# A change to a kernel

A Trainium2 kernel in raw Bass. Each change is traced through the code before it is run; then its result is given, and at the end why.

## The inputs

From the reference program:

~~~python
D_MODEL = 2048
BATCH = 1
SEQ = 256
DEPTH = 2
PLE_DIM = 256
POOL_EXPAND = 2
E_POOL = POOL_EXPAND * D_MODEL
POOL_WINDOWS = (2, 4, 8, 16)
N_POOL_GROUPS = len(POOL_WINDOWS)
G_POOL = E_POOL // N_POOL_GROUPS
N_HEADS = D_MODEL // 128
Q_RANK = 512
KV_RANK = 512
NOPE_DIM = 128
ROPE_DIM = 64
V_DIM = 128
QK_DIM = NOPE_DIM + ROPE_DIM
E_MLA = N_HEADS * V_DIM
ROPE_THETA = 10000.0
Q_BLOCK = 128
SM_SCALE = QK_DIM ** -0.5
NEG_INF = -1e30
EPS = 1e-6
N_POOL_LAYERS = (DEPTH + 1) // 2
N_MLA_LAYERS = DEPTH // 2
MLA_IN_DIM = Q_RANK + KV_RANK + ROPE_DIM + E_MLA
DEPTH_2 = 1
MEM_LEN = 256
HEAD_DIM = 64
A_WIDTH = 3 * D_MODEL // 8
A_HEADS = A_WIDTH // HEAD_DIM
A_PATTERNS = ((128, 1), (512, 4), (2048, 16))
B_WIDTH = D_MODEL // 4
B_HEADS = B_WIDTH // HEAD_DIM
BLOCK_Q = 128
C_HEADS = 4
C_VW = 3 * D_MODEL // 8
C_DV = C_VW // C_HEADS
C_DK = C_DV // 2
C_KW = C_HEADS * C_DK
C_GATE_RANK = 16
C_GATE_TAU = 16.0
C_CHUNK = 64
MIX_WIDTH = A_WIDTH + B_WIDTH + C_VW
def setup_inputs(seed=0):
    out = dict(first_inputs(seed))
    for name, value in second_inputs(seed + 1).items():
        if name != "x":
            out[name + "_2"] = value
    return out
def setup_inputs(seed=0):
    import zlib
    import numpy as np
    out = dict(_drawn_inputs(seed))
    spreads = {}
    factors = {'pool_scale': 2.949,
     'mla_q_norm': 4.87,
     'mla_kv_norm': 3.716,
     'ple_norm': 8.0,
     'mem_norm_2': 8.0,
     'f_bias_2': 64.0,
     'c_gate_b_2': 7.554,
     'c_norm_2': 5.779,
     'norm_cross_2': 8.0,
     'conv_b_2': 38.233,
     'norm_ffn_2': 8.0}
    for name, (base, spread) in spreads.items():
        noise = np.random.default_rng([zlib.crc32(name.encode()), seed]).standard_normal(out[name].shape)
        drawn = base * np.exp(spread * noise) if base else spread * noise
        out[name] = __import__('jax').numpy.asarray(drawn.astype(out[name].dtype))
    for name, factor in factors.items():
        out[name] = (out[name] * factor).astype(out[name].dtype)
    return out
~~~

## The kernel

This version passes the check below. Parts that the changes do not touch are left out, as marked.

~~~python
import math
from collections import defaultdict
from contextlib import ExitStack, contextmanager
import numpy as np
import concourse.bass as bass
from concourse import mybir
F32, F32R, I32 = mybir.dt.float32, mybir.dt.float32r, mybir.dt.int32
ACT = mybir.ActivationFunctionType
ALU = mybir.AluOpType
AXX = mybir.AxisListType.X
D = 2048
T = 256
KT = D // 128
NCH = D // 512
# ... lines 15 to 35 left out
MIN_W = (Q_RANK + KV_RANK + ROPE + D) // 7
ZW = 480
Z_COLS = [(c * ZW, min(ZW, Z_W - c * ZW)) for c in range(13)]
Z_ORDER = [12, 8, 9, 10, 11, 0, 1, 2, 3, 4, 5, 6, 7]
HYB_HEADS = A_H + B_H
HYB_UNITS = [3, 3] + [2] * 13 + [0] * (HYB_HEADS + 3 - 15)
OUT_ORDER = [0, 1, 2, 5, 6, 7, 3, 4]
OUT_UNITS = [(0, g) for g in OUT_ORDER[:7]] + [(1, g) for g in OUT_ORDER[:3]] + [(0, OUT_ORDER[7])] + [(1, g) for g in OUT_ORDER[3:]]
assert Z_FL == 8 * ZW and 12 * ZW <= Z_W - 16
# ... lines 45 to 51 stand in the diff
POOL_QUADS = [20, 24, 28]
P0, P1, P2, P3 = ([("plain", c, (k, k + 1)) for k in range(0, 20, 2)] for c in range(NCH))
PQ = [[("quad", n, k)] for n, k in enumerate(POOL_QUADS)]
POOL_OUT = [P0[:9] + P1[:1] + PQ[0] + P1[1:4] + PQ[1] + P1[4:7] + PQ[2] + P1[7:] + P0[9:],
            P2[:4] + PQ[0] + P2[4:7] + PQ[1] + P2[7:9] + P3[:1] + PQ[2] + P2[9:] + P3[1:]]
# ... lines 57 to 64 stand in the diff
DOWN_Y_STEPS = {6: 3, 7: 4, 11: 5, 13: 6, 17: 7, 22: 8}
DOWN_Y = [(0, 8), (8, 16), (16, 24), (24, 28), "sums", (28, 32), (32, 36), (36, 40), (40, 43)]
MLA_OUT_QUADS = [8, 12]
M2, M3 = ([("plain", c, (k, k + 1)) for k in range(0, 8, 2)] for c in (2, 3))
MQ = [[("quad", n, k)] for n, k in enumerate(MLA_OUT_QUADS)]
MLA_OUT = [[], M2[:3] + MQ[0] + M3[:2] + MQ[1] + M2[3:] + M3[2:]]
def quad_tables(first_unit, pairs, before):
# ... lines 72 to 74 left out
    for p, steps in enumerate(pairs):
        for kind, c, kts in steps:
            if kind == "plain":
# ... lines 78 to 89 left out
SINCE_POOL_OUT = 3 * 2 * len(POOL_QUADS)
POOL_LOADS, POOL_RELEASED, POOL_QUADS_END, POOL_PLAIN_END = quad_tables(UNITS_END["pool"], POOL_OUT, 0)
SINCE_MLA_OUT = SINCE_POOL_OUT + 3 * len(MLA_OUT_QUADS)
MLA_OUT_PAIR = UNITS_END["heads"] + 16
MLA_OUT_LOADS, MLA_OUT_RELEASED, MLA_OUT_QUADS_END, MLA_OUT_PLAIN_END = quad_tables(MLA_OUT_PAIR, MLA_OUT, SINCE_POOL_OUT)
DOWN_LOADS, DOWN_RELEASED, DOWN_QUADS_END, DOWN_PLAIN_END = quad_tables(UNITS_END["up"], DOWN, SINCE_MLA_OUT)
RELEASED = list(range(UNITS_END["pool"])) + POOL_RELEASED
RELEASED += range(UNITS_END["pool_out"] + SINCE_POOL_OUT, MLA_OUT_PAIR + SINCE_POOL_OUT)
RELEASED += MLA_OUT_RELEASED
# ... lines 99 to 105 stand in the diff
               ("k", 3), ("v", 3), ("gate", 6)]
BEFORE_HEADS = 3
HEAD_UNITS = {c: UNITS_END["uq"] + sum(8 if kind == "gate" else 2 for kind, _ in HEAD_CHUNKS[:n + 1]) for n, c in enumerate(HEAD_CHUNKS)}
STEP_UNITS = [3, 3] + [2, 3] * 6 + [0] * 4
OUT_STEPS = [0] * 14 + [2, 1, 1, 1]
FIRST_TURN = 11
AFTER_GATES = 14
assert sum(STEP_UNITS) == 36 and len(STEP_UNITS) == len(OUT_STEPS) == HEADS + 2
# ... lines 114 to 122 left out
def laid_out(inputs):
# ... lines 124 to 126 left out
    for _, name, row in GAINS:
# ... lines 128 to 131 left out
    def parted(w, *parts):
        return np.ascontiguousarray(np.concatenate([w[:, :, p].reshape(w.shape[0], -1) for p in parts], 1)[None])
    x_columns = [columns[0], features(np.asarray(inputs["x"])[0]).reshape(128, KT * T)]
    return {"x_features": np.ascontiguousarray(np.concatenate(x_columns, 1)), "mem_features": features(np.asarray(inputs["mem_2"])[0]),
            "mla_w_uq": parted(uq, slice(NOPE, None), slice(0, NOPE)), "mla_w_ukv": parted(ukv, slice(0, NOPE), slice(NOPE, None)),
# ... lines 137 to 171 left out
class Tally:
# ... lines 173 to 177 left out
    def add(self, name, k=1):
# ... lines 179 to 181 left out
    def slot(self, k=0):
        return (self.n.get("unit", 0) + self.n.get("more", 0) + k) % RING
    @contextmanager
    def loop(self, reg, turns, **per):
# ... lines 186 to 189 left out
        assert got == {k: v for k, v in per.items() if v}, f"loop counts {got}, said {per}"
# ... lines 191 to 193 left out
def units_of(nkt, width=512):
    per = 1024 // width if width < 256 else 2
    return [tuple(range(k, min(k + per, nkt))) for k in range(0, nkt, per)]
def build(nc, a, out):
# ... lines 198 to 200 left out
    def S(name):
        if name not in sems:
            sems[name] = ctx.enter_context(nc.semaphore(name))
        return sems[name]
    base = (nc.sbuf_base + 63) // 64 * 64
    limit = nc.sbuf_usable_end
    def at(name, off, shape, dt=F32):
        size = int(np.prod(shape[1:])) * 4
        assert base + off + size <= limit, (name, base + off + size - limit)
# ... lines 210 to 216 left out
    w_hi = fixed("w_hi", [128, RING, 1024], F32R)
    w_lo = fixed("w_lo", [128, RING, 1024], F32R)
# ... lines 219 to 222 left out
    junk = fixed("junk", [128, 512])
    sums = fixed("square_sums", [128, 16, 2, 4])
    ms = fixed("mean_square", [128, 16, 2])
# ... lines 226 to 248 left out
    part = arena("lo_part", 118784, [128, 4, T])
    yh = arena("pool_y_hi", 0, [128, 32, T], F32R)
    yl = arena("pool_y_lo", 32768, [128, 32, T], F32R)
# ... lines 252 to 292 left out
    HQH = [arena(f"hybrid_q_k_split{m}", MIX0 + 12416 + 3072 * m, [128, 2 * T], F32R) for m in range(2)]
    HQL = [arena(f"hybrid_q_lo{m}", MIX0 + 14464 + 3072 * m, [128, T], F32R) for m in range(2)]
# ... lines 295 to 353 left out
    class Paired:
# ... lines 355 to 363 left out
        def bank(self, c, tt):
            return ps[:, (4 * (c // 2) if self.both else 0) + 2 * self.set_of(c) + tt, :]
        def quad_banks(self, p):
            return [ps[:, (4 * (1 - p) if self.both else 4) + n, :] for n in range(4)]
# ... lines 368 to 379 left out
    down = Paired("down", fy, fyh, fyl, DOWN_Y, fsums, fsums_hi, fsums_lo, DOWN_QUADS, DOWN, DOWN_LOADS,
# ... lines 381 to 385 left out
    ps = ctx.enter_context(nc.psum_tensor("ps", [128, 8, 512], F32))[:]
# ... lines 387 to 410 left out
    X_PIECES = [0, 2, 4, 8, 12, 16]
# ... lines 412 to 419 left out
    def products(eng, linear, more=0):
        eng.wait_ge(S("w_used"), UNITS_END[linear] + RING + more + since(linear))
# ... lines 422 to 451 left out
    def _(sp):
        t = Tally()
        def unit(src, kts, width):
            slot = t.n.get("unit", 0) % RAW
            sp.wait_ge(S("w_lo"), t.product(1))
# ... lines 457 to 462 left out
        def chunk(w, nkt, col, width=512):
# ... lines 464 to 467 left out
        def x_piece(n):
            cols = slice(KT + X_PIECES[n] * T if n else 0, KT + X_PIECES[n + 1] * T)
# ... lines 470 to 478 left out
        for c, u in FIRST_UNITS:
            if (c, u) in X_BEFORE:
                x_piece(X_BEFORE[c, u])
            if u == 0:
                cols = slice(c * 512, c * 512 + 512)
# ... lines 484 to 495 left out
        def paired(x, w):
            for kts, c in x.loads:
                u = t.n["unit"]
                sp.wait_ge(S("w_lo"), RAW + RELEASED[u - RAW] + 1)
                sp.dma_start(raw[:, u % RAW, 0:512 * len(kts)].rearrange("p (k n) -> p k n", n=512),
                             w[:, kts[0]:kts[-1] + 1, c * 512:c * 512 + 512]).then_inc(S(f"raw_full{u % RAW}"), 16)
                t.add("unit")
            t.add("more", 3 * len(x.quads) * (2 if x.both else 1))
# ... lines 504 to 546 left out
        for tt in range(2):
# ... lines 548 to 552 left out
    def _(pe):
        t = Tally()
        pe.sem_inc(S("w_used"), RING)
# ... lines 556 to 561 left out
        def to_bank(src, f0, tiles=2):
# ... lines 563 to 580 left out
        def chunk(xhi, xlo, nkt, width=512, ready=None):
            for _ in chunk_units(xhi, xlo, nkt, width, ready):
                pass
        def chunk_units(xhi, xlo, nkt, width=512, ready=None, order=None, first=True):
# ... lines 585 to 589 left out
            for kts in units:
                slot = t.slot()
                pe.wait_ge(S("w_lo"), t.product(RAW + 1))
                for n, k in enumerate(kts):
                    if ready:
                        ready(k)
                    wh = w_hi[:, slot, n * width:(n + 1) * width]
                    wl = w_lo[:, slot, n * width:(n + 1) * width]
                    for tt in range(2):
                        tok = slice(tt * 128, tt * 128 + 128)
# ... lines 600 to 603 left out
                last.then_inc(S("w_used"), 1)
# ... lines 605 to 609 left out
        def feature_chunk(xs, nkt, banks, width=512, ready=None):
            for _ in feature_units(xs, nkt, banks, width, ready):
                pass
        def feature_units(xs, nkt, banks, width=512, ready=None, first=True, halved=False):
# ... lines 614 to 616 left out
            for kts in units:
                slot = t.slot()
                if not halved or kts[0]:
                    pe.wait_ge(S("w_lo"), t.product(RAW + 1))
                for n, k in enumerate(kts):
# ... lines 622 to 624 left out
                    if halved and k == 1:
                        pe.wait_ge(S("w_lo"), t.product(RAW + 1))
                    if ready:
                        ready(k)
                    for j in range(width // 128):
                        cols = slice(n * width + j * 128, n * width + j * 128 + 128)
# ... lines 631 to 635 left out
                last.then_inc(S("w_used"), 1)
# ... lines 637 to 641 left out
        def feature_pairs(xhi, xlo, nkt, width=512, ready=None):
            for _ in pair_units(xhi, xlo, nkt, width, ready):
                pass
        def pair_units(xhi, xlo, nkt, width=512, ready=None):
# ... lines 646 to 648 left out
            for kts in units:
                slot = t.slot()
                pe.wait_ge(S("w_lo"), t.product(RAW + 1))
                for n, k in enumerate(kts):
                    if ready:
                        ready(k)
                    for j in range(width // 128):
                        cols = slice(n * width + j * 128, n * width + j * 128 + 128)
                        wh, wl = w_hi[:, slot, cols], w_lo[:, slot, cols]
# ... lines 658 to 661 left out
                last.then_inc(S("w_used"), 1)
# ... lines 663 to 667 left out
        def first_chunk(src, source_ready=None, width=512, banks_ready=None, run=chunk, early=0):
            first = t.n["bank"] - early
# ... lines 670 to 703 left out
        def split_ready(name, before=0):
# ... lines 705 to 719 left out
        def first_chunks():
# ... lines 721 to 724 left out
            two = [feature_units(xhl, KT, 0, ready=tile, halved=True), feature_units(xhl, KT, 1, ready=square_sums, first=False, halved=True)]
            for c, _ in FIRST_UNITS:
                next(two[c])
            for units in two:
                assert next(units, None) is None
            pe.wait_ge(S("x_sum_read"), 1)
        def pool_group(pooled, first=False):
            if first:
# ... lines 733 to 741 left out
        for _ in range(10):
# ... lines 743 to 748 left out
        def times(dst, yh_, yl_, wh, wl, first, final):
            pe.matmul(dst, yh_, wh, start=first, stop=False)
            pe.matmul(dst, yh_, wl, start=False, stop=False)
            return pe.matmul(dst, yl_, wh, start=False, stop=final)
        def paired(x, split, ending=()):
            def pair(p):
# ... lines 755 to 759 left out
                def y_ready(k):
                    if p == 0:
                        piece = [n for n, tiles in enumerate(x.tiles) if tiles != "sums" and tiles[0] <= k < tiles[1]][0]
                        if begins(("y", piece)):
                            pe.wait_ge(S(split), piece + 1)
                def weight_slot(ahead=0):
                    pe.wait_ge(S("w_lo"), t.product(RAW + 1 + ahead))
                    return w_hi[:, t.slot(ahead)], w_lo[:, t.slot(ahead)]
                def plain(c, kts):
                    y_ready(kts[0])
                    wh, wl = weight_slot()
                    for n, k in enumerate(kts):
                        cols = slice(n * 512, n * 512 + 512)
                        for tt in range(2):
                            tok = slice(tt * 128, tt * 128 + 128)
                            last = times(x.bank(c, tt), x.yh[:, k, tok], x.yl[:, k, tok], wh[:, cols], wl[:, cols],
                                         begins((c, tt)), (c, kts) == final[c] and n == len(kts) - 1)
                    last.then_inc(S("w_used"), 1)
                    t.add("unit")
                def block(dst, name, yh_, yl_, final=False):
                    wh, wl = weight_slot()
                    for n in range(2):
                        cols = slice(n * 512, n * 512 + 512)
                        last = times(dst, yh_[:, n], yl_[:, n], wh[:, cols], wl[:, cols], n == 0 and begins(name), final and n == 1)
                    last.then_inc(S("w_used"), 1)
                    t.add("more")
                def quad(q, k):
                    e1, e5, e6, e7 = x.quad_banks(p)
                    c, last = 2 * p, q == len(x.quads) - 1
                    y_ready(k)
                    y1, y2 = slice(k, k + 2), slice(k + 2, k + 4)
                    t0, t1 = slice(0, 128), slice(128, 256)
                    block(e1, "e1", x.yh[:, y1, t0], x.yl[:, y1, t0], last)
                    block(x.bank(c + 1, 0), (c + 1, 0), x.sums_hi[2][:, q], x.sums_lo[:, 2, q])
                    if x.both:
                        block(e5, "e5", x.yh[:, y1, t1], x.yl[:, y1, t1], last)
                    else:
                        block(e5, "e5", x.sums_hi[3][:, q], x.sums_lo[:, 3, q], last)
                    block(e7, "e7", x.sums_hi[0][:, q], x.sums_lo[:, 0, q], last)
                    block(x.bank(c, 0), (c, 0), x.yh[:, y2, t0], x.yl[:, y2, t0])
                    block(e6, "e6", x.sums_hi[1][:, q], x.sums_lo[:, 1, q], last)
                    block(x.bank(c, 1), (c, 1), x.yh[:, y2, t1], x.yl[:, y2, t1])
# ... lines 802 to 816 stand in the diff
                    s = x.set_of(0)
                    pe.wait_ge(S(f"mm_free{s}"), t.at(f"set{s}", 1))
                elif x.both:
                    pe.wait_ge(S("quads_read"), x.pairs_before + 1)
                else:
                    s = x.set_of(2)
                    pe.wait_ge(S(f"mm_free{s}"), t.at(f"set{s}", 1))
                steps = x.steps[p][:-len(ending)] if p == 1 and ending else x.steps[p]
                for kind, c, kts in steps:
# ... lines 826 to 828 left out
                    if kind == "plain":
                        plain(c, kts)
                    else:
                        if c == 0 and not x.both:
                            pe.wait_ge(S(split), len(POOL_Y) + 1)
                        elif c == 0 and p == 0:
                            pe.wait_ge(S(split), x.tiles.index("sums") + 1)
                        quad(c, kts)
                if p == 1 and ending:
                    turned_ending(NCH - 1)
# ... lines 839 to 843 left out
        paired(pool_out, "y_lo")
        pe.wait_ge(S("quads_read"), 2)
        def layer_end(n, ready_ple, last):
            updated = lambda g: pe.wait_ge(S("h_post"), 4 * n + g // 2 + 1)
            for c in range(NCH):
                chunk(ph, pl, 2, ready=ready_ple if c == 0 else None)
                if c == 2:
# ... lines 851 to 853 left out
                    else:
                        pe.wait_ge(S("quads_read"), 3)
# ... lines 856 to 877 left out
        for tt in range(2):
            last = pe.transpose(TB(b)[0:64, tt * 128:tt * 128 + 128], kpe[:, tt, :], ident)
        last.then_inc(S("t_full"), 1)
        for _ in range(3):
# ... lines 882 to 918 left out
        def mla_heads():
            S_BANK, P_BANK, O_BANK = (TB((t.n["bank"] + b) % 4) for b in range(1, 4))
            for i in range(HEADS + 2):
# ... lines 922 to 938 left out
                if i < HEADS:
# ... lines 940 to 944 left out
                    for q, c0, nk in ((1, 128, 256), (0, 0, 128)):
                        tok = slice(q * 128, q * 128 + 128)
# ... lines 947 to 955 left out
        for _ in out_units:
# ... lines 957 to 976 left out
        for u, _ in enumerate(z_units([8])):
# ... lines 978 to 983 left out
        for u, _ in enumerate(z_units([9])):
# ... lines 985 to 995 left out
        def gla_diagonal():
            for tt in range(2):
                tok = slice(tt * 128, tt * 128 + 128)
# ... lines 999 to 1015 left out
        for u, _ in enumerate(z_units([10])):
# ... lines 1017 to 1040 left out
        for u, _ in enumerate(z_units([2])):
# ... lines 1042 to 1056 left out
        for _ in z_units([3]):
# ... lines 1058 to 1092 left out
        def hybrid_heads():
            T_BANK, S_BANK, P_BANK, O_BANK = (TB(b) for b in range(4))
            A0_ = AT["a"]
            out_units = None
            for i in range(HYB_HEADS + 3):
# ... lines 1098 to 1146 left out
                if 1 <= i <= HYB_HEADS:
# ... lines 1148 to 1155 left out
                    if hd < A_H:
                        split, low = HQH[hd % 2], HQL[hd % 2]
                        for q in range(2):
                            dst, tok = S_BANK[:, q * 128:q * 128 + T], slice(q * 128, q * 128 + 128)
# ... lines 1160 to 1182 left out
        chunk(xh, xl, KT, ready=early_turns(h, lambda g: chunk_out(pe, "out2", g // 2), 6))
        first_chunk(h, lambda g: chunk_out(pe, "out2", g // 2), early=6)
        def cross_heads():
            values = chunk_units(xmh, xml, KT, ready=split_ready("mem_split", KT // 2))
            T_BANK, S_BANK, P_BANK, O_BANK = TB(0), (TB(1), TB(2)), (TB(3), TB(0)), (TB(1), TB(2))
# ... lines 1188 to 1222 left out
            evacuated(pe, "cq")
# ... lines 1224 to 1238 left out
            assert next(values, None) is None
# ... lines 1240 to 1246 left out
        first_two = [chunk_units(xh[:, 12:16], xl[:, 12:16], 4, ready=heads_split, first=n == 0) for n in range(2)]
# ... lines 1248 to 1252 left out
        co_out = lambda g: chunk_out(pe, "co", g // 2)
        for u, _ in enumerate(chunk_units(xh[:, 12:16], xl[:, 12:16], 4)):
# ... lines 1255 to 1259 left out
        first_chunk(h, lambda g: chunk_out(pe, "co", g // 2), run=feature_pairs, early=6)
        banks_read(pe, t)
        def rstd_row(k):
            if k == 4:
                pe.wait_ge(S("ffn_diag"), 1)
                chunk_out(pe, "co", 3)
                for tt in range(2):
                    last = pe.matmul(ps[:, 0, tt * 128:tt * 128 + 128], fones, diag[:, tt, :], start=True, stop=True)
                last.then_inc(S("ffn_row"), 1)
        feature_chunk(xhl, KT, 1, ready=rstd_row)
        pe.wait_ge(S("ffn_row_read"), 1)
        with pe.Fori(0, 9) as g, t.loop(g, 9, unit=16, chunk=2, set0=1, set1=1):
            feature_chunk(xhl, KT, 0)
# ... lines 1273 to 1279 stand in the diff
        t = Tally()
        def hi(k):
            for _ in range(k):
                u = t.n.get("unit", 0)
                if t.reg is not None or u < TOTAL_UNITS:
                    slot = u % RAW
                    full = 16 * (u // RAW + 1)
                    act.wait_ge(S(f"raw_full{slot}"), t.reg * (t.per["unit"] * 16 // RAW) + full if t.reg is not None else full)
                    act.wait_ge(S("w_used"), t.product(1))
                    act.activation(w_hi[:, t.slot(), :], raw[:, slot, :], ACT.Copy).then_inc(S("w_hi"), 1)
                t.add("unit")
        def chunk(units):
# ... lines 1292 to 1294 left out
            act.wait_ge(S("w_used"), t.product(RING - LEAD))
# ... lines 1296 to 1311 left out
        def square(src, dst, scale=1.0, width=512):
            if t.n.get("junk"):
                act.wait_ge(S("junk_written"), t.at("junk"))
            act.activation(junk[:, 0:width], src, ACT.Square, scale=scale, accum_out=dst).then_inc(S("junk_written"), 1)
            t.add("junk")
        def group(g, g0=None, src=None, slot=None, features=None):
# ... lines 1318 to 1321 left out
            if src is not None:
                c, tt = g // 2, g % 2
                square(src[:, tt, c * 512:(c + 1) * 512], sums[:, slot, tt, c:c + 1])
# ... lines 1325 to 1338 left out
        def first_chunk(g0=None, src=None, slot=None, features=None, early=0, ready=None, begun=0):
# ... lines 1340 to 1351 left out
            if src is not None:
                act.wait_ge(S("junk_written"), t.at("junk"))
                act.sem_inc(S(f"sums{slot}"), 1)
# ... lines 1355 to 1357 left out
            act.wait_ge(S("w_used"), t.product(RING - LEAD))
# ... lines 1359 to 1361 left out
        def root(slot):
            act.wait_ge(S("mean_square"), slot)
            act.activation(rt[:, slot, :], ms[:, slot, :], ACT.Sqrt).then_inc(S("root"), 1)
# ... lines 1365 to 1381 left out
        act.activation(junk[:, 0:1], onesq[:, 0:1], ACT.Copy)
        def first_hi(k, sem):
            act.activation(xh[:, k, :], xt[:, k, :], ACT.Copy, scale=xg[:, k:k + 1]).then_inc(S(sem), 1)
        def halves_hi(c, between=None):
            act.wait_ge(S(f"raw_first_half{c}"), 16)
            act.activation(w_hi[:, c, 0:512], raw[:, c, 0:512], ACT.Copy).then_inc(S("w_hi_first_half"), 1)
# ... lines 1388 to 1390 left out
            act.activation(w_hi[:, c, 512:1024], raw[:, c, 512:1024], ACT.Copy).then_inc(S("w_hi"), 1)
# ... lines 1392 to 1407 left out
        def lo_part_out(banks, dst=part, nt=4):
            t.add("chunk")
            act.wait_ge(S("w_used"), t.product(RING - LEAD))
            act.wait_ge(S("part_free"), t.at("part", 1))
# ... lines 1412 to 1419 left out
        def y_hi(n):
            k = slice(*POOL_Y[n])
            act.activation(yh[:, k, :], y32[:, k, :], ACT.Copy).then_inc(S("y_hi"), 1)
        def product_hi(src):
            cols = src.shape[-1]
            act.wait_ge(S("w_used"), t.product(1))
            act.activation(w_hi[:, t.slot(), 0:cols], src, ACT.Copy).then_inc(S("w_hi"), 1)
            t.add("more")
        def loaded(n, cols=1024):
# ... lines 1429 to 1483 left out
        act.wait_ge(S("w_used"), RING + UNITS_END["pool"] - 8)
# ... lines 1485 to 1498 left out
        def layer_end(n, slot, next_groups):
            root(slot)
            for c in range(NCH):
                if c:
                    s = chunk(1)
                else:
                    s = t.n["chunk"] % 2
                    t.add("chunk")
                    act.wait_ge(S("w_used"), t.product(RING - LEAD + 1))
# ... lines 1508 to 1520 left out
        def square_mixed(c, linear="pool_out", slot=1):
# ... lines 1522 to 1524 left out
            act.wait_ge(S("junk_written"), t.at("junk"))
            act.sem_inc(S("squared_out"), 1)
        assert t.n["unit"] == UNITS_END["pool"] + 6, t.n
        for n, (kind, _, kts) in enumerate(POOL_OUT[0]):
# ... lines 1529 to 1540 left out
        for n, (kind, _, kts) in enumerate(POOL_OUT[1]):
# ... lines 1542 to 1563 left out
        for tt in range(2):
# ... lines 1565 to 1568 left out
        for tt in range(2):
# ... lines 1570 to 1578 left out
        for tt in range(2):
# ... lines 1580 to 1582 left out
        for tt in range(2):
# ... lines 1584 to 1608 left out
        def head_out(kind, c):
            n = CHUNKS_END["uq"] + HEAD_CHUNKS.index((kind, c))
            act.wait_ge(S("w_used"), RING + HEAD_UNITS[kind, c] + SINCE_POOL_OUT)
# ... lines 1612 to 1639 left out
        def mla_heads():
# ... lines 1641 to 1644 left out
            for i in range(HEADS + 2):
# ... lines 1646 to 1651 left out
                if 1 <= i <= HEADS:
                    hd = i - 1
                    act.wait_ge(S("at_L"), hd + 1)
                    for q, (c0, n) in enumerate(((0, 128), (128, 256))):
                        last = act.activation(MLG[hd % 3][:, c0:c0 + n], MLG[hd % 3][:, c0:c0 + n], ACT.Exp, bias=mnmx[:, hd % 4, q:q + 1],
                                              accum_out=mpsm[:, hd % 4, q:q + 1])
# ... lines 1658 to 1668 left out
        def out_first():
# ... lines 1670 to 1674 left out
            act.wait_ge(S("w_used"), t.product(RING - LEAD))
# ... lines 1676 to 1685 left out
        for n, (kind, _, kts) in enumerate(MLA_OUT[1]):
# ... lines 1687 to 1707 left out
        act.wait_ge(S("junk_written"), t.at("junk"))
# ... lines 1709 to 1769 left out
        for u in range(8):
# ... lines 1771 to 1775 left out
            if u == 3:
                act.wait_ge(S("gla_out_read"), 1)
                for tt in range(2):
                    act.activation(osq[:, tt], oc[:, tt], ACT.Square).then_inc(S("gla_squares"), 1)
# ... lines 1780 to 1792 left out
        def hybrid_heads():
# ... lines 1794 to 1796 left out
            for i in range(HYB_HEADS + 3):
# ... lines 1798 to 1810 left out
                if 2 <= i < HYB_HEADS + 2:
                    hd = i - 2
                    act.wait_ge(S("at_L"), A0_ + hd + 1)
                    for q, (c0, n) in enumerate(((0, 128), (128, 256))):
                        last = act.activation(HLG[hd % 3][:, c0:c0 + n], HLG[hd % 3][:, c0:c0 + n], ACT.Exp, bias=hnmx[:, hd % 4, q:q + 1],
                                              accum_out=hpsm[:, hd % 4, q:q + 1])
# ... lines 1817 to 1836 left out
        for u in range(KT // 2):
            hi(1)
            if u in (1, 4):
                from_bank(ckT[:, u // 4 * 2:u // 4 * 2 + 2, :].rearrange("p h n -> p (h n)"), (slice(0, 128), slice(0, 512)))
# ... lines 1841 to 1845 left out
        def cross_heads():
            S_BANK, P_BANK, O_BANK = (TB(1), TB(2)), (TB(3), TB(0)), (TB(1), TB(2))
# ... lines 1848 to 1850 left out
            def exponentials(hd):
                act.wait_ge(S("cross_max"), hd + 1)
                for q in range(2):
                    last = act.activation(CP[hd][:, q, :], S_BANK[hd % 2][:, q * 256:q * 256 + 256], ACT.Exp, scale=128 ** -0.5,
                                          bias=cnmx[:, hd, q:q + 1], accum_out=cpsm[:, hd, q:q + 1])
# ... lines 1856 to 1899 left out
        with act.Fori(0, 9) as g, t.loop(g, 9, unit=16, chunk=2, conv=1, part=2):
# ... lines 1901 to 1906 left out
        def square_out(c):
            chunk_out(act, "down", c)
            for tt in range(2):
                square(h[:, tt, c * 512:(c + 1) * 512], sums[:, 12, tt, c:c + 1])
            act.wait_ge(S("junk_written"), t.at("junk"))
            act.sem_inc(S("squared_out"), 1)
        def y_hi(n):
            if DOWN_Y[n] == "sums":
# ... lines 1915 to 1918 left out
            else:
                k = slice(*DOWN_Y[n])
# ... lines 1921 to 1937 left out
        assert t.n["unit"] == UNITS_END["up"] + 6, t.n
        for n, (kind, _, kts) in enumerate(DOWN[0]):
# ... lines 1940 to 1943 left out
        for n, (kind, _, kts) in enumerate(DOWN[1]):
            step_hi(kind, kts)
            if n in (23, 26):
                square_out((26 - n) // 3)
            if n == 30:
                square_out(2)
        act.activation(rt[:, 13, :], ms[:, 11, :], ACT.Sqrt)
# ... lines 1951 to 1959 stand in the diff
            for kind, c0 in OUT_PIECES:
                if kind == "gained":
                    act.activation(h[:, tt, c0:c0 + 512], h[:, tt, c0:c0 + 512], ACT.Copy, scale=rstd[:, 12, tt:tt + 1])\
                       .then_inc(S("final_gained_out"), 1)
    @block.vector
    def _(dve):
        t = Tally()
        dve.sem_inc(S("w_lo"), RAW)
# ... lines 1968 to 1977 left out
        def lo(k):
            for _ in range(k):
                u = t.n.get("unit", 0)
                if t.reg is not None or u < TOTAL_UNITS:
                    dve.wait_ge(S("w_hi"), t.product(1))
                    dve.tensor_tensor(w_lo[:, t.slot(), :], raw[:, u % RAW, :], w_hi[:, t.slot(), :].bitcast(F32), ALU.subtract)\
                       .then_inc(S("w_lo"), 1)
                t.add("unit")
        def product_lo(src):
            cols = src.shape[-1]
            dve.wait_ge(S("w_hi"), t.product(1))
            dve.tensor_tensor(w_lo[:, t.slot(), 0:cols], src, w_hi[:, t.slot(), 0:cols].bitcast(F32), ALU.subtract).then_inc(S("w_lo"), 1)
            t.add("more")
        def step_lo(kind, kts):
            u = t.n["unit"]
            if kind == "plain":
# ... lines 1994 to 2014 left out
        def y_sum(x, n, sem, before):
            s3, s2, s4 = (x.sums[:, m] for m in range(3))
# ... lines 2017 to 2027 left out
        def columns_out(x, dst, c):
            dve.wait_ge(S("quads_read"), x.pairs_before + c // 2 + 1)
            dve.wait_ge(S("w_used"), RING + x.plain_end[c])
            for tt in range(2):
                cols = dst[:, tt, c * 512:c * 512 + 512]
                last = dve.tensor_tensor(cols, cols, x.bank(c, tt), ALU.add)
            last.then_inc(S(f"mm_free{x.set_of(c)}"), 1)
        def chunk(units):
# ... lines 2036 to 2038 left out
            dve.wait_ge(S("w_used"), t.product(RING - LEAD))
# ... lines 2040 to 2043 left out
        def xpose_lo(dst, hi_part, nkt, g0=None):
            for g in range(nkt // 2):
                dve.wait_ge(S("x_hi"), t.at("xh", 1))
                b = t.n["bank"] % 4
                if g0 is None:
                    k = slice(2 * g, 2 * g + 2)
# ... lines 2050 to 2059 left out
        def group(g, g0=None, features=None, sem=None):
            k = slice(2 * g, 2 * g + 2)
# ... lines 2062 to 2092 left out
        def mean(slot, width, cols=NCH):
            link(dve.reduce_sum(ms[:, slot, :], sums[:, slot, :, 0:cols], AXX))
            dve.tensor_scalar(ms[:, slot, :], ms[:, slot, :], 1.0 / width, EPS, ALU.mult, ALU.add).then_inc(S("mean_square"), 1)
# ... lines 2096 to 2099 left out
        def norm(slot, width=D):
            dve.wait_ge(S(f"sums{slot}"), 1)
# ... lines 2102 to 2124 left out
        def halves_lo(c, between=None):
# ... lines 2126 to 2130 left out
            dve.wait_ge(S("w_hi"), c + 1)
            dve.tensor_tensor(w_lo[:, c, 512:1024], raw[:, c, 512:1024], w_hi[:, c, 512:1024].bitcast(F32), ALU.subtract)\
               .then_inc(S("w_lo"), 1)
# ... lines 2134 to 2160 left out
        def chunk_sum(dst, banks):
            n = t.n.get("chunk", 0)
            t.add("chunk")
            dve.wait_ge(S("lo_part"), t.at("part", 1))
# ... lines 2165 to 2221 left out
        for g in range(WB):
# ... lines 2223 to 2227 left out
            if g == 0:
# ... lines 2229 to 2235 left out
                dve.tensor_scalar(rrow, ps[:, 0, 0:T], 1.0 / D, EPS, ALU.mult, ALU.add).then_inc(S("x_mean_square"), 1)
# ... lines 2237 to 2290 left out
        def layer_end(n, slot, mixer, *next_groups):
            if n == 0:
                dve.wait_ge(S("squared_out"), NCH)
            else:
                evacuated(dve, mixer)
                dve.wait_ge(S("squared_out"), NCH + 3)
            mean(slot, D)
            inverse(slot)
            def update(c):
                cols = slice(c * 512, c * 512 + 512)
# ... lines 2301 to 2318 left out
            for c in range(NCH):
# ... lines 2320 to 2325 left out
                dve.wait_ge(S("w_used"), t.product(RING - LEAD))
# ... lines 2327 to 2359 left out
        def quads_mixed(p, n, x=pool_out):
            e1, e5, e6, e7 = x.quad_banks(p)
            o1, o2 = ([outt[:, tt, c * 512:c * 512 + 512] for c in (2 * p, 2 * p + 1)] for tt in range(2))
            if n == 0:
                dve.wait_ge(S("w_used"), RING + x.quads_end[p])
# ... lines 2365 to 2372 left out
            else:
                stepped()
                dve.tensor_tensor(o2[1], o1[1], e7, ALU.add).then_inc(S("quads_read"), 1)
        assert t.n["unit"] == UNITS_END["pool"] + 6, t.n
        for n, (kind, _, kts) in enumerate(POOL_OUT[0]):
# ... lines 2378 to 2391 left out
        for n, (kind, _, kts) in enumerate(POOL_OUT[1]):
# ... lines 2393 to 2430 left out
        for tt in range(2):
# ... lines 2432 to 2446 left out
            dve.tensor_tensor(xl[:, k, :], TB(t.n["bank"] % 4).rearrange("p (k n) -> p k n", n=T), xh[:, k, :].bitcast(F32), ALU.subtract)\
               .then_inc(S("out_pair"), 1)
            t.add("xh")
        def mla_heads():
            S_BANK, O_BANK = (TB((t.n["bank"] + b) % 4) for b in (1, 3))
# ... lines 2452 to 2520 left out
        for n, (kind, _, kts) in enumerate(MLA_OUT[1]):
# ... lines 2522 to 2680 left out
        def hybrid_heads():
            T_BANK, S_BANK, O_BANK = TB(0), TB(1), TB(3)
            A0_ = AT["a"]
            dve.wait_ge(S("rel_in"), 64)
            for i in range(HYB_HEADS + 3):
# ... lines 2686 to 2707 left out
                if i < A_H:
                    own, other = (slice(64 * m, 64 * m + 64) for m in (i % 2, 1 - i % 2))
                    split, low = HQH[i % 2], HQL[i % 2]
# ... lines 2711 to 2713 left out
                    dve.tensor_tensor(split[other, T:], T_BANK[own, T:], split[own, T:].bitcast(F32), ALU.subtract).then_inc(S("at_TE"), 1)
# ... lines 2715 to 2743 left out
        def cross_heads():
            S_BANK, O_BANK = (TB(1), TB(2)), (TB(1), TB(2))
# ... lines 2746 to 2790 left out
        for tt in range(2):
# ... lines 2792 to 2822 left out
        def up_sum(dst, banks, nt):
            s = (t.n["chunk"]) % 2
            t.add("chunk")
            dve.wait_ge(S("lo_part"), t.at("part", 1))
# ... lines 2827 to 2837 left out
        def y_lo(n):
            dve.wait_ge(S("fy_hi"), n + 1)
            if DOWN_Y[n] == "sums":
                for m in range(3):
                    last = dve.tensor_tensor(fsums_lo[:, m], fsums[:, m], fsums_hi[m].bitcast(F32), ALU.subtract)
            else:
                k = slice(*DOWN_Y[n])
                last = dve.tensor_tensor(fyl[:, k, :], fy[:, k, :], fyh[:, k, :].bitcast(F32), ALU.subtract)
            last.then_inc(S("fy_lo"), 1)
# ... lines 2847 to 2855 left out
        with dve.Fori(0, 8) as g, t.loop(g, 8, unit=16, chunk=2, chain=7, conv=1, pair=1, part=2):
# ... lines 2857 to 2888 left out
        products(dve, "up")
        y_sum(down, 0, "y_pairs", 11)
        lo(1)
        y_sum(down, 1, "y_pairs", 11)
        lo(1)
        y_sum(down, 2, "y_pairs", 11)
        lo(1)
        y_sum(down, 3, "y_pairs", 11)
        def quads_out(p, n):
            e1, e5, e6, e7 = down.quad_banks(p)
            h1, h2 = ([h[:, tt, c * 512:c * 512 + 512] for c in (2 * p, 2 * p + 1)] for tt in range(2))
            if n == 0:
                dve.wait_ge(S("w_used"), RING + DOWN_QUADS_END[p])
# ... lines 2902 to 2913 left out
            else:
                stepped()
                dve.tensor_tensor(h2[0], h2[0], e7, ALU.add)
                dve.tensor_tensor(h2[1], h2[1], e7, ALU.add).then_inc(S("quads_read"), 1)
        assert t.n["unit"] == UNITS_END["up"] + 6, t.n
        for n, (kind, _, kts) in enumerate(DOWN[0]):
# ... lines 2920 to 2927 left out
        for n, (kind, _, kts) in enumerate(DOWN[1]):
            step_lo(kind, kts)
            if n == 0:
                columns_out(down, h, 1)
            if n == 3:
                columns_out(down, h, 0)
            if 23 <= n <= 23 + 3:
                quads_out(1, n - 23)
            if n == 23 + 4:
                columns_out(down, h, 2)
        t.add("chunk", 3)
        cols = slice(1536, 2048)
        dve.wait_ge(S("final_gain_in"), 16)
# ... lines 2941 to 2963 stand in the diff
        def load(dst, src, sem):
            pool.dma_start(dst, src).then_inc(S(sem), 16)
        def layer_end(n):
            if n == 0:
                products(pool, "pool", 8)
            else:
                heads_done(pool, "a")
            load(pgain, a["post_norm"][n:n + 1, :].broadcast_to([128, D]), "post_gain_in")
            pool.wait_ge(S("post_gain_in"), 16 * (n + 1))
            for m in range(NCH):
# ... lines 2974 to 2976 left out
                else:
                    chunk_out(pool, "mla_out", c)
                    if c >= 1:
                        pool.wait_ge(S("squared_out"), NCH + c)
# ... lines 2981 to 2983 left out
                cols = slice(c * 512, c * 512 + 512)
                for tt in range(2):
                    last = pool.tensor_tensor(outt[:, tt, cols], outt[:, tt, cols], pgain[:, cols], ALU.mult)
# ... lines 2987 to 2996 left out
        for tt in range(2):
# ... lines 2998 to 3022 left out
        for tt in range(2):
# ... lines 3024 to 3035 left out
        products(pool, "up")
        load(fgain, a["norm_final_2"].unsqueeze(0).broadcast_to([128, D]), "final_gain_in")
        pool.wait_ge(S("final_gain_in"), 16)
        for n, c in enumerate((1, 0, 2)):
            pool.wait_ge(S("squared_out"), NCH + 3 + n + 1)
            cols = slice(c * 512, c * 512 + 512)
            for tt in range(2):
                last = pool.tensor_tensor(h[:, tt, cols], h[:, tt, cols], fgain[:, cols], ALU.mult)
# ... lines 3044 to 3049 left out
def kernel(**inputs):
# ... lines 3051 to 3059 left out
    out = nc.dram_tensor("out_0", (1, T, D), F32, kind="ExternalOutput").ap()
# ... lines 3061 to 3063 left out
~~~

## The check

Each version is built for the chip and then run in the instruction-level simulator with its race detector on. The run must end, and the outputs must be finite and agree with the reference within bounds. A version can fail by a data race, a semaphore race, a deadlock, NaN or inf, wrong values, a read of memory that it has not written, or a refusal by the build. The simulator fills memory that was never written with NaN and refuses most reads of bytes that still belong to an earlier tile.

## Change 1, to the kernel above

~~~diff
--- before.py
+++ after.py
@@ -45,7 +45,7 @@
 RAW, RING, LEAD = 8, 4, 3
 LINEARS = [("pool", 160, 24), ("pool_out", 64, 4), ("proj0", 4, 4), ("gate0", 32, 4), ("mla_in", 24, 3), ("uq", 12, 6),
            ("heads", 48, 12), ("mla_out", 32, 4), ("proj1", 4, 4), ("gate1", 32, 4), ("ckv", 8, 1), ("z", 104, 13),
-           ("out2", 32, 4), ("cq", 8, 1), ("cv", 8, 1), ("co", 8, 4), ("up", 176, 22), ("down", 90, 4)]
+           ("out2", 32, 4), ("cq", 8, 1), ("cv", 8, 1), ("co", 8, 4), ("up", 176, 22), ("down", 88, 4)]
 UNITS_END = {n: sum(u for _, u, _ in LINEARS[:k + 1]) for k, (n, _, _) in enumerate(LINEARS)}
 CHUNKS_END = {n: sum(c for _, _, c in LINEARS[:k + 1]) for k, (n, _, _) in enumerate(LINEARS)}
 TOTAL_UNITS = UNITS_END["down"]
@@ -57,8 +57,8 @@
 POOL_Y = [(0, 4), (4, 8), (8, 12), (12, 20), (20, 24), "sums", (24, 28), (28, 32)]
 DOWN_QUADS = [24, 28, 32, 36]
 DOWN_WHOLE = [tuple(range(k, min(k + 2, FKT))) for k in (*range(0, 24, 2), 40, 42)]
-DOWN_ENDING = DOWN_WHOLE[:11] + [(k,) for k in (22, 23, 40, 41, 42)]
-D0, D1, D2, D3 = ([("plain", c, kts) for kts in (DOWN_ENDING if c == NCH - 1 else DOWN_WHOLE)] for c in range(NCH))
+D0, D1, D2, D3 = ([("plain", c, kts) for kts in DOWN_WHOLE] for c in range(NCH))
+DOWN_ENDING = DOWN_WHOLE[-RING:]
 DQ = [[("quad", n, k)] for n, k in enumerate(DOWN_QUADS)]
 DOWN = [D0[:10] + DQ[0] + D1[:4] + DQ[1] + D1[4:8] + DQ[2] + D1[8:12] + DQ[3] + D1[12:] + D0[10:],
         D2[:4] + DQ[0] + D2[4:8] + DQ[1] + D2[8:12] + DQ[2] + D3[:4] + DQ[3] + D2[12:] + D3[4:]]
@@ -99,7 +99,7 @@
 RELEASED += range(UNITS_END["mla_out"] + SINCE_MLA_OUT, UNITS_END["up"] + SINCE_MLA_OUT)
 RELEASED += DOWN_RELEASED
 ALL_PRODUCTS = TOTAL_UNITS + SINCE_MLA_OUT + 3 * 2 * len(DOWN_QUADS)
-assert len(RELEASED) == TOTAL_UNITS and len(POOL_LOADS) == 64 and len(MLA_OUT_LOADS) == 16 and len(DOWN_LOADS) == 90
+assert len(RELEASED) == TOTAL_UNITS and len(POOL_LOADS) == 64 and len(MLA_OUT_LOADS) == 16 and len(DOWN_LOADS) == 88
 assert all(r <= UNITS_END["mla_out"] + SINCE_MLA_OUT - RAW + n for n, r in enumerate(MLA_OUT_RELEASED[-RAW:]))
 assert POOL_RELEASED[-RAW:] == [UNITS_END["pool_out"] + SINCE_POOL_OUT - RAW + n for n in range(RAW)]
 HEAD_CHUNKS = [("gate", 3), ("k", 0), ("v", 0), ("k", 1), ("gate", 4), ("v", 1), ("k", 2), ("gate", 5), ("v", 2),
@@ -802,15 +802,29 @@
                     t.add("unit", 4)
                     t.add("more", -4)
                 def turned_ending(c):
-                    for tt in range(2):
+                    whole, split = ending[:2], ending[2:]
+                    spare = x.quad_banks(1)[0]
+                    slots = [(w_hi[:, t.slot(m)], w_lo[:, t.slot(m)]) for m in range(len(ending))]
+                    def tiles(to, tt, m, first_col=0, width=512, first=False, final=False):
                         tok = slice(tt * 128, tt * 128 + 128)
-                        for m, k in enumerate(ending):
-                            wh, wl = weight_slot(m) if tt == 0 else (w_hi[:, t.slot(m)], w_lo[:, t.slot(m)])
-                            last = times(x.bank(c, tt), x.yh[:, k, tok], x.yl[:, k, tok], wh[:, 0:512], wl[:, 0:512], False, k == ending[-1])
-                            if tt == 0 and k == ending[-1]:
-                                last.then_inc(S("down_half"), 1)
-                            if tt == 1:
-                                last.then_inc(S("w_used"), 1)
+                        wh, wl = slots[m]
+                        for n, k in enumerate(ending[m]):
+                            cols = slice(n * 512 + first_col, n * 512 + first_col + width)
+                            last = times(to, x.yh[:, k, tok], x.yl[:, k, tok], wh[:, cols], wl[:, cols], first and n == 0,
+                                         final and k == ending[m][-1])
+                        return last
+                    for m in range(len(ending)):
+                        weight_slot(m)
+                        last = tiles(x.bank(c, 0), 0, m, final=m == len(ending) - 1)
+                    last.then_inc(S("down_half"), 1)
+                    for m in range(len(whole)):
+                        tiles(x.bank(c, 1), 1, m).then_inc(S("w_used"), 1)
+                    for m in range(len(whole), len(ending)):
+                        last = tiles(x.bank(c, 1)[:, 0:256], 1, m, 0, 256, final=m == len(ending) - 1)
+                    last.then_inc(S("down_half"), 1)
+                    pe.wait_ge(S("quads_read"), x.pairs_before + 2)
+                    for m in range(len(whole), len(ending)):
+                        tiles(spare[:, 0:256], 1, m, 256, 256, m == len(whole), m == len(ending) - 1).then_inc(S("w_used"), 1)
                     t.add("unit", len(ending))
                 final = {c: (c, kts) for kind, c, kts in x.steps[p] if kind == "plain"}
                 if p == 0:
@@ -1273,7 +1287,7 @@
             feature_chunk(xhl, KT, 1)
         feature_chunk(xhl, KT, 0, 384)
         feature_chunk(xhl, KT, 1, 384)
-        paired(down, "fy_lo", [kts[0] for _, _, kts in DOWN[1][-RING:]])
+        paired(down, "fy_lo", DOWN_ENDING)
         assert t.n["unit"] == TOTAL_UNITS and t.n["chunk"] == CHUNKS_END["down"], t.n
     @block.scalar
     def _(act):
@@ -1951,9 +1965,14 @@
         act.wait_ge(S("final_gained"), NCH - 1)
         for tt in range(2):
             act.wait_ge(S("last_added"), tt + 1)
-            square(h[:, tt, 1536:2048], sums[:, 12, tt, 3:4])
+            if tt == 0:
+                square(h[:, tt, 1536:2048], sums[:, 12, tt, 3:4])
+            else:
+                act.activation(junk[:, 256:512], h[:, tt, 1536:1792], ACT.Square, accum_out=sums[:, 15, tt, 3:4]).then_inc(S("half_squared"), 1)
+                act.wait_ge(S("last_added"), 3)
+                square(h[:, tt, 1792:2048], sums[:, 12, tt, 3:4], width=256)
             act.wait_ge(S("junk_written"), t.at("junk"))
-            act.wait_ge(S("last_mean_square"), 1)
+            act.wait_ge(S("last_mean_square"), tt + 1)
             act.activation(rt[:, 12, tt:tt + 1], sums[:, 12, tt, 3:4], ACT.Sqrt, scale=1.0 / D, bias=ms[:, 12, tt:tt + 1])\
                .then_inc(S("last_root"), 1)
             act.wait_ge(S("last_rstd"), tt + 1)
@@ -2941,23 +2960,31 @@
         dve.wait_ge(S("final_gained"), NCH - 1)
         link(dve.reduce_sum(ms[:, 12, :], sums[:, 12, :, 0:3], AXX))
         dve.tensor_scalar(ms[:, 12, :], ms[:, 12, :], 1.0 / D, EPS, ALU.mult, ALU.add).then_inc(S("last_mean_square"), 1)
-        def last_columns(tt):
-            if tt == 0:
-                dve.wait_ge(S("down_half"), 1)
+        dve.wait_ge(S("down_half"), 1)
+        dve.tensor_tensor(h[:, 0, cols], h[:, 0, cols], down.bank(NCH - 1, 0), ALU.add).then_inc(S("last_added"), 1)
+        def last_half(n):
+            if n == 0:
+                dve.wait_ge(S("down_half"), 2)
+                dve.tensor_tensor(h[:, 1, cols], h[:, 1, cols], down.bank(NCH - 1, 1), ALU.add).then_inc(S("last_added"), 1)
             else:
                 dve.wait_ge(S("w_used"), RING + ALL_PRODUCTS)
-            dve.tensor_tensor(h[:, tt, cols], h[:, tt, cols], down.bank(NCH - 1, tt), ALU.add).then_inc(S("last_added"), 1)
-        last_columns(0)
+                dve.wait_ge(S("last_added"), 2)
+                to = h[:, 1, 1792:2048]
+                dve.tensor_tensor(to, to, down.quad_banks(1)[0][:, 0:256], ALU.add).then_inc(S("last_added"), 1)
         for tt in range(2):
             dve.wait_ge(S("last_root"), tt + 1)
             dve.reciprocal(rstd[:, 12, tt:tt + 1], rt[:, 12, tt:tt + 1]).then_inc(S("last_rstd"), 1)
             dve.wait_ge(S("last_rstd"), tt + 1)
             dst = h[:, tt, 1024:1536]
             dve.tensor_scalar(dst, dst, rstd[:, 12, tt:tt + 1], None, ALU.mult).then_inc(S("final_added_out"), 1)
-            if tt == 0:
-                last_columns(1)
             dst = h[:, tt, cols]
             dve.scalar_tensor_tensor(dst, dst, rstd[:, 12, tt:tt + 1], fgain[:, cols], ALU.mult, ALU.mult).then_inc(S("final_added_out"), 1)
+            if tt == 0:
+                last_half(0)
+                last_half(1)
+                dve.wait_ge(S("half_squared"), 1)
+                dve.scalar_tensor_tensor(ms[:, 12, 1:2], sums[:, 15, 1, 3:4], 1.0 / D, ms[:, 12, 1:2], ALU.mult, ALU.add)\
+                   .then_inc(S("last_mean_square"), 1)
     @block.gpsimd
     def _(pool):
         t = Tally()
~~~

### Trace

1. The hunks in diff order.
 - "down" goes from 90 to 88 units.
 - D3 now uses `DOWN_WHOLE`, and `DOWN_ENDING = DOWN_WHOLE[-RING:]`.
 - The load-count assert becomes 88.
 - `turned_ending` is rewritten. It touches `bank(3, 0)`, `bank(3, 1)`, a spare quad bank, `down_half`, `w_used` and `quads_read`.
 - The call passes `DOWN_ENDING`.
 - ACT's final squares for tt=1 are split. They touch `junk`, `sums` slot 15, the new `half_squared`, `last_added` up to 3 and `last_mean_square` up to 2.
 - DVE's tail moves the last additions into `last_half` and adds a `scalar_tensor_tensor` on `ms[:, 12, 1:2]`.

2. Do the counts agree? `DOWN_WHOLE` has 12 pairs from 0 to 22, then the entries at 40 and 42. `DOWN_Y` ends at 43, so the last entry is `(42,)`, giving 14 entries. Four columns give 56 plain units; four quads in each of two pairs at 4 units give 32. The total is 88, as both the table and the assert say. The old count was 42+16+32 = 90. `DOWN_ENDING` is (20,21), (22,23), (40,41), (42,).

3. Do the hard-coded step numbers still fit? `DOWN[1]` is D2 at 0-3, quad 4, D2 at 5-8, quad 9, D2 at 10-13, quad 14, D3 at 15-18, quad 19, D2 at 20-21 and D3 at 22-31: 32 steps. ACT's `n == 30` and DVE's 23-26 and 27 all exist. D2 still ends at 21, so `columns_out(down, h, 2)` at 27 waits for products before the ending. ACT's `square_out(2)` at 30 depends on DVE's step 27, and nothing printed makes that depend on a later ACT step. The bodies of `step_hi` and `step_lo` are partly left out; a one-tile unit `(42,)` already occurs in D0 to D2.

4. Can PE get all four ending slots? `steps` drops the last 4 entries, steps 28-31. Each `weight_slot(m)` waits for `w_lo` of unit m ahead, m = 0..3. With RING = 4 the slots are distinct, and filling the last needs only step 27 released. The `slots` list builds only access patterns; the first loop waits for each m before any use. `w_used` rises twice in the whole loop and twice in the spare loop: 4 increments for `t.add("unit", 4)`. So `RING + ALL_PRODUCTS` is reached exactly at the last spare matmul.

5. Which banks does the ending use? Pool counts multiply `len(DOWN_QUADS)` by 2, so `both` holds for down. `quad_banks(1)[0]` is `4 * (1 - 1) + 0` = bank 0. `bank(3, tt)` is 4 + 2*set + tt, in banks 4-7. The spare cannot overlap column 3.

6. Is bank 0 free when the spare starts? It last held e1 of pair 1, written up to step 19 and read by DVE in `quads_out(1, ...)`. PE waits `quads_read >= x.pairs_before + 2`. Each pair's last quad read increments once, so that value comes from `h2[1] ... e7`, the final instruction of `quads_out(1, 3)`. The Trainium skill's PSUM page states that the VectorE queue is strict FIFO, and its VectorE page that the next operation does not start until the pipe empties when held. The earlier stages of `quads_out` also stand before a `stepped()` call, so the e1 readers precede it. DVE reaches that point at step 26 without needing any ending product, so the wait cannot close a cycle.

7. Does accumulation give the right sums? For tt=0, all four entries cover 512 columns with start False onto column 3's running sum. For tt=1, entries 0 and 1 cover 512 columns; entries 2 and 3 cover columns 0:256 in `bank(3, 1)`, and 256:512 in the spare. In the spare, start is true only for m = 2, n = 0, first product; k = 40, 41, 42 accumulate after it. For k = 41 the weight columns are 512+256 to 1024, inside the slot. Every (k, column) appears once.

8. No stop matmul writes columns 256:512 of `bank(3, 1)` before DVE reads them; the stop matmul on columns 0:256 of that bank comes before the read. The Trainium skill's PSUM page says `last_mm` has no observable effect on hardware, and that hardware allows a synchronised read of a partial sum. The read waits for `down_half` 2, set by the last matmul into that bank, and matmuls complete in program order. Values there are complete up to k = 23, as intended.

9. Does a read meet a write in one bank? At `down_half` 1 DVE reads `bank(3, 0)` while PE writes `bank(3, 1)`. At 2 DVE reads `bank(3, 1)` while PE writes bank 0. Bank 0 is read only after the last `w_used`. Each pair is in different banks.

10. DVE's order for tt=1: `last_half(0)` adds 512 columns into `h[:, 1, cols]`, making `last_added` 2. `last_half(1)` waits for 2, so its same-engine read of columns 1792:2048 is ordered, and makes 3. Meanwhile ACT after 2 reads 1536:1792 only, disjoint from the DVE write. It reads 1792:2048 after 3. DVE's final overwrite of both halves waits for `last_root` 2, which follows both squares: the second through `junk_written`, the first through `half_squared`.

11. Does `junk` collide? The tt=0 square writes 0:512 and ACT waits for `junk_written` afterwards. The half square writes 256:512, and the 256-wide square writes 0:256. These are disjoint. Slot 15 is inside the 16 slots of `sums`, and `accum_out` writes it before `half_squared`; DVE waits for that before reading.

12. Could the new `ms[:, 12, 1:2]` update read a stale value on the same engine? Its last writer before the update is the `tensor_scalar` that sets `last_mean_square` 1. ACT waits for 1 before `last_root` 1, and DVE waited for `last_root` 1 before the update. The chain orders it. ACT's tt=0 bias is element 0, disjoint. For tt=1 ACT waits for 2. The value is (three columns)/D + EPS + half/D, and ACT adds the other half/D inside Sqrt.

13. Can the tail stall? ACT tt=1 needs `last_added` 2, then 3, then `last_mean_square` 2. DVE needs `down_half` 2, all `w_used`, and `half_squared`, which ACT gives after `last_added` 2. After its four weight slots, PE needs only `quads_read`. `final_added_out` still rises twice per tt in the same order, so the stores see the same counts. All operands suit VectorE: one PSUM input per addition.

14. The riskiest access is the reuse of bank 0 as the spare. It is closed by `pe.wait_ge(S("quads_read"), x.pairs_before + 2)` on one side and `RING + ALL_PRODUCTS` on the other. The remaining doubt lies in left-out staging code and in how slot 15 was used earlier. The forecast is a pass.

Verdict before the run: it passes the check (chance of passing: 85 in 100).

### Result

The version passed the check.

## Why change 1 passed

A near version failed with a data race:

~~~text
PsumBankConflict: PSUM bank conflict (core 0): DVE READ(ps) and the earlier PE WRITE(ps) both use PSUM bank 5, partitions 0-31, and nothing orders them: the earlier instruction is PE instruction #12388 and engine DVE is only synchronized with PE instructions through #12385.
Prior Instruction I-12688 :  PE Matmult out=[dt.float32@ps_set+2816:[[4096, 128], [1, 256]]] in=[dt.float32r@w_hi_50_set+3328:[[4096, 128], [1, 256]], dt.float32r@ffn_y_lo_191_set+10880:[[11008, 128], [1, 128]]] start_tensor_calc=False stop_tensor_calc=True tile_size=(128, 128) tile_position=(0, 0)  update:S[w_used]++1
[cut]
~~~

From that version to this one:

~~~diff
--- before.py
+++ after.py
@@ -803,20 +803,27 @@
                     t.add("more", -4)
                 def turned_ending(c):
-                    last_k = ending[-1][-1]
-                    for tt in range(2):
+                    whole, split = ending[:2], ending[2:]
+                    spare = x.quad_banks(1)[0]
+                    slots = [(w_hi[:, t.slot(m)], w_lo[:, t.slot(m)]) for m in range(len(ending))]
+                    def tiles(to, tt, m, first_col=0, width=512, first=False, final=False):
                         tok = slice(tt * 128, tt * 128 + 128)
-                        for m, kts in enumerate(ending):
-                            wh, wl = weight_slot(m) if tt == 0 else (w_hi[:, t.slot(m)], w_lo[:, t.slot(m)])
-                            for n, k in enumerate(kts):
-                                parts = (256, 256) if tt == 1 and k == last_k else (512,)
-                                for part, width in enumerate(parts):
-                                    to = slice(part * width, part * width + width)
-                                    cols = slice(n * 512 + to.start, n * 512 + to.stop)
-                                    last = times(x.bank(c, tt)[:, to], x.yh[:, k, tok], x.yl[:, k, tok], wh[:, cols], wl[:, cols], False,
-                                                 k == last_k and part + 1 == len(parts))
-                                    if k == last_k and (tt, part) != (1, 1):
-                                        last.then_inc(S("down_half"), 1)
-                            if tt == 1:
-                                last.then_inc(S("w_used"), 1)
+                        wh, wl = slots[m]
+                        for n, k in enumerate(ending[m]):
+                            cols = slice(n * 512 + first_col, n * 512 + first_col + width)
+                            last = times(to, x.yh[:, k, tok], x.yl[:, k, tok], wh[:, cols], wl[:, cols], first and n == 0,
+                                         final and k == ending[m][-1])
+                        return last
+                    for m in range(len(ending)):
+                        weight_slot(m)
+                        last = tiles(x.bank(c, 0), 0, m, final=m == len(ending) - 1)
+                    last.then_inc(S("down_half"), 1)
+                    for m in range(len(whole)):
+                        tiles(x.bank(c, 1), 1, m).then_inc(S("w_used"), 1)
+                    for m in range(len(whole), len(ending)):
+                        last = tiles(x.bank(c, 1)[:, 0:256], 1, m, 0, 256, final=m == len(ending) - 1)
+                    last.then_inc(S("down_half"), 1)
+                    pe.wait_ge(S("quads_read"), x.pairs_before + 2)
+                    for m in range(len(whole), len(ending)):
+                        tiles(spare[:, 0:256], 1, m, 256, 256, m == len(whole), m == len(ending) - 1).then_inc(S("w_used"), 1)
                     t.add("unit", len(ending))
                 final = {c: (c, kts) for kind, c, kts in x.steps[p] if kind == "plain"}
@@ -2959,8 +2966,10 @@
             if n == 0:
                 dve.wait_ge(S("down_half"), 2)
+                dve.tensor_tensor(h[:, 1, cols], h[:, 1, cols], down.bank(NCH - 1, 1), ALU.add).then_inc(S("last_added"), 1)
             else:
                 dve.wait_ge(S("w_used"), RING + ALL_PRODUCTS)
-            to = h[:, 1, 1536 + n * 256:1792 + n * 256]
-            dve.tensor_tensor(to, to, down.bank(NCH - 1, 1)[:, n * 256:n * 256 + 256], ALU.add).then_inc(S("last_added"), 1)
+                dve.wait_ge(S("last_added"), 2)
+                to = h[:, 1, 1792:2048]
+                dve.tensor_tensor(to, to, down.quad_banks(1)[0][:, 0:256], ALU.add).then_inc(S("last_added"), 1)
         for tt in range(2):
             dve.wait_ge(S("last_root"), tt + 1)
~~~

The easiest place to break is the last column of token tile 1: DVE reads the bank, to finish the first 256 columns, while PE still has products to make for the other 256. This version keeps those products out of the bank being read. `tiles(x.bank(c, 1)[:, 0:256], ...)` ends the work there and raises `down_half` to 2; the rest goes to `spare`, `x.quad_banks(1)[0]`, which is bank 0. Bank 0 is reused only after `pe.wait_ge(S("quads_read"), x.pairs_before + 2)`, and DVE reads it only after `RING + ALL_PRODUCTS`.

The near version split the last product by columns inside `x.bank(c, tt)[:, to]`. Its message names a DVE read and PE matmult #12388, both in PSUM bank 5, with DVE synchronized only through #12385: three matmults, one `times` call, were still unordered. The PE output at offset 2816 is 5*512 + 256, the second half of that bank. The message does not name the DVE instruction; likely it is the addition of `down.bank(NCH - 1, 1)[:, n * 256:n * 256 + 256]` at n = 0.

The deciding rule is in the message and in the Trainium skill's PSUM page: two engines must be ordered per bank and quadrant, not per address. The page says overlap on the chip raises an error; neither version's chip run is shown (not run).

The trace in hindsight. The forecast was right. Steps 5, 6 and 9 decided it: the spare bank, its guard, and no bank shared by PE and DVE at once. Step 5 leaves the numbers of column 3's banks open ("banks 4-7"); the message gives bank 5 for the conflict, which agrees. Its "Pool counts" is a wrong name: the printed factor 2 on `len(DOWN_QUADS)` stands in `ALL_PRODUCTS`, which counts the products of all linears; the conclusion that `both` holds for down is unaffected. Steps 2, 4 and 7 recount correctly: 88 units, four `w_used` increments, each column once. Step 6 cites "when held" for the DVE order, which the printed code does not show to apply; it also names the strict FIFO queue and the `stepped()` call, whose body is left out, as are the middle stages of `quads_out`. Step 3 rests on left-out parts of `step_hi` and `step_lo`, and step 14 admits slot 15's earlier use is unseen; the pass settles these doubts for the simulator.

To carry over. When an accumulation is split so that another engine can read half early, check that the remaining matmuls write a different PSUM bank (or at least a different quadrant), and that the earlier readers there are waited for before the first new write.
